# A change to a kernel

A Trainium2 kernel in raw Bass. Each change is traced through the code before it is run; then its result is given, and at the end why.

## The inputs

From the reference program:

~~~python
D_MODEL = 1024
BATCH = 1
SEQ = 1024
DEPTH = 1
DEC_BATCH = 8
DEC_SEQ = 1
PAST_LEN = 1024
PAGE_SIZE = 128
MIX_WIDTH = D_MODEL
HEAD_DIM = 64
CONV_A_WIDTH = MIX_WIDTH // 4
CONV_A_KERNEL = 31
H_DELTA = (3 * MIX_WIDTH) // (8 * HEAD_DIM)
H_FOX = (3 * MIX_WIDTH) // (8 * HEAD_DIM)
DELTA_WIDTH = H_DELTA * HEAD_DIM
FOX_WIDTH = H_FOX * HEAD_DIM
SHORT_CONV = 4
DELTA_CHUNK = 64
Q_BLOCK = 128
FORGET_BIAS_INIT = 2.0
D_FF = ((-(-8 * D_MODEL // 3) + 255) // 256) * 256
SPLITS = [
    CONV_A_WIDTH,
    2 * CONV_A_WIDTH,
    2 * CONV_A_WIDTH + 3 * DELTA_WIDTH,
    2 * CONV_A_WIDTH + 4 * DELTA_WIDTH,
    2 * CONV_A_WIDTH + 4 * DELTA_WIDTH + H_DELTA,
    2 * CONV_A_WIDTH + 4 * DELTA_WIDTH + 2 * H_DELTA,
    2 * CONV_A_WIDTH + 4 * DELTA_WIDTH + 2 * H_DELTA + 3 * FOX_WIDTH,
]
N_IN = SPLITS[-1] + H_FOX
kernel_name = 'hymba_conformer_gdn_fox_step'
~~~

The reference program's inputs, by name, type and shape:

~~~text
x_prompt: float32 [1, 1024, 1024]
x_sample: float32 [8, 1, 1024]
cache_k: float32 [1, 80, 128, 6, 64]
cache_v: float32 [1, 80, 128, 6, 64]
cache_logf: float32 [1, 80, 128, 6]
page_table: int32 [8, 8]
state_conv_a: float32 [1, 8, 30, 256]
state_conv_b: float32 [1, 8, 3, 1152]
state_delta: float32 [1, 8, 6, 64, 64]
w_in: float32 [1, 1024, 3218]
conv_a_w: float32 [1, 31, 256]
conv_a_b: float32 [1, 256]
ln_a_g: float32 [1, 256]
ln_a_b: float32 [1, 256]
conv_b_w: float32 [1, 4, 1152]
a_log: float32 [1, 6]
dt_bias: float32 [1, 6]
norm_b_g: float32 [1, 64]
f_bias: float32 [1, 6]
w_out: float32 [1, 1024, 1024]
g_pre_mix: float32 [1, 1024]
g_post_mix: float32 [1, 1024]
g_pre_ffn: float32 [1, 1024]
g_post_ffn: float32 [1, 1024]
w_gate: float32 [1, 1024, 2816]
w_up: float32 [1, 1024, 2816]
w_down: float32 [1, 2816, 1024]
~~~

## The kernel

This version passes the check below. Parts that the changes do not touch are left out, as marked.

~~~python
from contextlib import ExitStack
import concourse.bass as bass
import numpy as np
from concourse import mybir
F32 = mybir.dt.float32
F32R = mybir.dt.float32r
I32 = mybir.dt.int32
ALU = mybir.AluOpType
ACT = mybir.ActivationFunctionType
AX_X = mybir.AxisListType.X
P = 128
D = 1024
SEQ = 1024
NS = 8
T = SEQ + NS
KD = D // P
# ... lines 17 to 20 left out
HD = 64
H = 6
PAIRS = H // 2
DW = H * HD
# ... lines 25 to 29 left out
NC = SEQ // P
# ... lines 31 to 37 left out
NV = DW + 3 * H
FIRST_TILES = COL_BETA // P
QC_TILES = 2 * DW // P
NPROJ = FIRST_TILES + QC_TILES
T_A, T_GATE, T_QB, T_KB, T_VB, T_Z, T_QC, T_KC = 0, 2, 4, 7, 10, 13, 16, 19
# ... lines 43 to 53 left out
O_PROJ = O_VTOK + 9 * NV * 4 + 24
O_H = O_PROJ + NPROJ * T * 4
O_W = O_H + 2 * KD * T * 4
O_END = 229344
COLS = KD * T * 4
# ... lines 59 to 72 left out
def semaphores(nc, ctx, *names):
    got = [nc.alloc_semaphore(n) for n in names]
    ctx.own.extend(got)
    return got
def constants(nc, m):
    off = O_CONST
# ... lines 79 to 112 left out
    assert off <= O_VTOK, off
def fox_sample_tensors(nc, m):
    at = nc.alloc_sbuf_tensor_at
# ... lines 116 to 121 left out
    off = past + 288
    assert off + 192 + PAIRS * NS * 2 * 4 <= O_END
# ... lines 124 to 129 left out
def first_delta_tensors(nc, m):
    tile = [P, 2 * PAIRS, HD]
    size = 2 * PAIRS * HD * 4
    at = nc.alloc_sbuf_tensor_at
# ... lines 134 to 142 left out
    assert 5 * size <= (T_GATE - T_A) * T * 4
    m.d_far = O_W + 2 * size
    assert 2 * size <= 4096 and 2 * size <= T * 4
def output_weights(nc, m):
    at = nc.alloc_sbuf_tensor_at
    far = O_H + COLS
# ... lines 149 to 152 left out
    assert lo_at[in_first - 1] + 4096 <= O_END and lo_at[KD - 1] + 4096 <= O_H
    assert lo_at[3] + 4096 <= O_FOX
# ... lines 155 to 166 left out
def load_rows(eng, m, c, to, signal):
    for e in range(2):
        src = m.rows_dram[e, :, c].unsqueeze(0).broadcast_to([HD, 2, 2 * PAIRS * HD])
        eng.dma_start(to[e * HD:(e + 1) * HD].rearrange("p k n t -> p k (n t)"), src).then_inc(signal, 16)
# ... lines 171 to 173 left out
class RowNorm:
    def __init__(self, nc, ctx, tag, off):
        at = nc.alloc_sbuf_tensor_at
        self.sums, self.mean, self.root, self.work = [
            at(f"{tag}_{t}", [P, NC + 1], F32, offset=off + n * 64) for n, t in enumerate(("sums", "mean", "root", "work"))]
        self.squared, self.with_eps, self.rooted, self.inverted, self.chain = semaphores(
            nc, ctx, *[f"{tag}_{n}" for n in ("squared", "with_eps", "rooted", "inverted", "chain")])
        self.steps = 0
    def square(self, act, src, junk, c, n):
        act.activation(junk, src, ACT.Square, accum_out=self.sums[0:n, c:c + 1]).then_inc(self.squared, 1)
# ... lines 184 to 228 left out
        at = nc.alloc_sbuf_tensor_at
        self.raw = [at(f"{tag}_raw{s}", [P, KD, P], F32, offset=off + s * 4096) for s in range(2)]
        self.lo = [at(f"{tag}_wlo{s}", [P, KD, P], F32R, offset=off + s * 4096) for s in range(2)]
        self.hi = [at(f"{tag}_whi{s}", [P, KD, P], F32R, offset=off + 8192 + s * 4096) for s in range(2)]
        self.end = off + 16384
def load_norm_rows(nc, m, h_hi, h_lo):
# ... lines 235 to 242 stand in the diff
        w_lo = at("wv_lo", [P, KD, NV], F32R, offset=off + 2 * KD * NV * 4)
        off += 3 * KD * NV * 4
        g_rows = at("ld_g_rows", [P, D], F32, offset=off)
        x = [at(f"ld_x{s}", [P, D], F32, offset=off + 4096 + s * 4096) for s in range(4)]
# ... lines 247 to 250 left out
        assert off + 34048 <= O_H
# ... lines 252 to 254 left out
        ps_t = [ctx.enter_context(nc.psum_tensor(f"ld_ps_t{s}", [P, KD, P], F32)) for s in range(2)]
        ps = ctx.enter_context(nc.psum_tensor("ps_rows", [P, 4, 512], F32))
        (ident_in, g_in, const_in, params_in, gate_cols_in, w_hi_cut, w_lo_cut, scaled, turned, hi_done, lo_done, multiplied, copied,
         cleared, cols_turned, cols_done, warm, next_cut) = semaphores(
             nc, ctx, "ident_in", "ld_g_in", "const_in", "params_in", "wv_gate_cols_in", "wv_hi_cut", "wv_lo_cut", "ld_scaled",
# ... lines 260 to 265 stand in the diff
        HALF_D, HALF_K = D // 2, KD // 2
        w_in = semaphores(nc, ctx, *[f"wv_in{k}" for k in range(KD)])
        w = m.w_in[0].rearrange("(k p) n -> p k n", p=P)
        with nc.Block() as block:
# ... lines 270 to 276 stand in the diff
                sp.dma_start(x[0][:, 0:HALF_D], m.x_prompt[0, 0:P, 0:HALF_D]).then_inc(part_in, 16)
                sp.dma_start(x[0][:, HALF_D:D], m.x_prompt[0, 0:P, HALF_D:D]).then_inc(x_in[0], 16)
                sp.dma_start(g_rows[:], m.g_pre_mix[0:1, :].to_broadcast([P, D])).then_inc(g_in, 16)
                sp.dma_start(m.ident[:], m.tables[0]).then_inc(ident_in, 16)
                sp.dma_start(raw[:, :, DW + H:NV], w[:, :, COL_BETA:COL_QC]).then_inc(gate_cols_in, 16)
# ... lines 282 to 286 left out
                    load(c)
                for s in range(2):
                    sp.dma_start(ring.raw[s][:], w[:, :, s * P:(s + 1) * P]).then_inc(next_in[s], 16)
                sp.wait_ge(const_in, 17 * 16)
            @block.gpsimd
# ... lines 292 to 297 stand in the diff
                    pool.dma_start(rows_a[r:r + KD, :], v.rearrange("l (k p) -> (l k) p", p=P)).then_inc(params_in, 16)
                for v, r in ((m.conv_a_b, CONV_A_B), (m.ln_a_g, LN_G), (m.ln_a_b, LN_B)):
                    pool.dma_start(rows_a[r:r + 2, :], v.rearrange("l (k p) -> (l k) p", p=P)).then_inc(params_in, 16)
                pool.dma_start(rows_a[CONV_A_W:N_COLS_A, :],
                               m.conv_a_w.rearrange("l w (k p) -> (l w k) p", p=P)).then_inc(params_in, 16)
# ... lines 303 to 314 left out
                for n, t in enumerate((m.eye64, m.keep64)):
                    pool.dma_start(t[:], m.tables[9 + n, :, HD:P]).then_inc(const_in, 16)
                pool.wait_ge(cleared, 2)
# ... lines 318 to 320 left out
            def _(act):
                def square(c):
                    n = rows_of(c)
                    act.wait_ge(x_in[c % 4], 16 * (c // 4 + 1))
                    if c >= 3:
                        act.wait_ge(turned, c - 2)
                    norm.square(act, x[c % 4][0:n], xs[c % 3][0:n], c, n)
                    norm.take_root(act, c, c, n)
                def turn(c):
# ... lines 330 to 341 stand in the diff
                    act.wait_ge(w_in[k], 16)
                    act.copy(w_hi[:, k], raw[:, k]).then_inc(w_hi_cut, 1)
                act.wait_ge(part_in, 16)
                act.activation(xs[0][:, 0:HALF_D], x[0][:, 0:HALF_D], ACT.Square, accum_out=norm.work[:, 1:2]).then_inc(
                    part_squared, 1)
# ... lines 347 to 353 left out
                act.copy(h_hi[:, 0:HALF_K, tokens(0)], ps_t[0][:, 0:HALF_K]).then_inc(part_hi, 1)
                cut_high(1)
                act.wait_ge(turned, 1)
                act.copy(h_hi[:, HALF_K:KD, tokens(0)], ps_t[0][:, HALF_K:KD]).then_inc(hi_done, 1)
# ... lines 358 to 364 left out
                for c in range(1, tiles):
                    if c + 1 < tiles:
                        square(c + 1)
                    turn(c)
                    if c >= 2:
# ... lines 370 to 376 stand in the diff
                def scale(c):
                    n = rows_of(c)
                    norm.take_mean(dve, c, n)
                    norm.invert(dve, c, c, n)
                    dve.wait_ge(norm.inverted, c + 1)
                    if c == 0:
                        dve.wait_ge(g_in, 16)
                    dve.scalar_tensor_tensor(out=xs[c % 3][0:n], in0=x[c % 4][0:n], scalar=norm.factor(c, n),
                                             in1=g_rows[0:n], op0=ALU.mult, op1=ALU.mult).then_inc(scaled, 1)
                def turn(c):
                    n = rows_of(c)
# ... lines 388 to 393 stand in the diff
                dve.wait_ge(warm, 1)
                def cut_low(k):
                    dve.wait_ge(w_hi_cut, k + 1)
                    dve.tensor_tensor(w_lo[:, k], raw[:, k], w_hi[:, k].bitcast(F32), ALU.subtract).then_inc(w_lo_cut, 1)
# ... lines 398 to 405 left out
                for cols, signal in ((slice(0, HALF_D), part_scaled), (slice(HALF_D, D), scaled)):
# ... lines 407 to 410 left out
                dve.tensor_tensor(h_lo[:, 0:HALF_K, tokens(0)], ps_t[0][:, 0:HALF_K],
                                  h_hi[:, 0:HALF_K, tokens(0)].bitcast(F32), ALU.subtract).then_inc(part_lo, 1)
                cut_low(1)
                dve.wait_ge(hi_done, 1)
                dve.tensor_tensor(h_lo[:, HALF_K:KD, tokens(0)], ps_t[0][:, HALF_K:KD],
                                  h_hi[:, HALF_K:KD, tokens(0)].bitcast(F32), ALU.subtract).then_inc(lo_done, 1)
                for k in (2, 3):
                    cut_low(k)
                scale(1)
                for k in (4, 5, 6, 7):
                    cut_low(k)
                for c in range(1, tiles):
# ... lines 423 to 428 stand in the diff
                dve.tensor_copy(m.cols_a[:], ps_t[1][:, 0, 0:N_COLS_A]).then_inc(cols_done, 1)
                dve.tensor_copy(m.cols_b[:], ps_t[1][:, 1, 0:N_COLS_B]).then_inc(cols_done, 1)
            @block.tensor
            def _(pe):
                def turn(c):
                    n = rows_of(c)
                    pe.wait_ge(scaled, c + 1)
                    if c >= 2:
                        pe.wait_ge(lo_done, c - 1)
                    for k in range(KD):
                        last = pe.transpose(ps_t[c % 2][:, k, 0:n], xs[c % 3][0:n, k * P:(k + 1) * P], m.ident[0:n, 0:n])
                    last.then_inc(turned, 1)
                def multiply(c, blocks):
                    n = rows_of(c)
                    if c == 0 and blocks[-1] < HALF_K:
                        pe.wait_ge(part_lo, 1)
                    else:
                        pe.wait_ge(lo_done, c + 1)
                    if c >= 4:
                        pe.wait_ge(copied, c - 3)
                    for k in blocks:
                        if c == 0:
                            pe.wait_ge(w_lo_cut, k + 1)
                        hi, lo = h_hi[:, k, tokens(c)], h_lo[:, k, tokens(c)]
                        for i, (a, b) in enumerate(((hi, w_hi), (hi, w_lo), (lo, w_hi))):
                            last = pe.matmul(ps[0:n, c % 4, 0:NV], a, b[:, k], start=(k == 0 and i == 0),
# ... lines 455 to 460 stand in the diff
                pe.wait_ge(ident_in, 16)
                for blocks, ready, signal in ((range(HALF_K), part_scaled, part_turned),
                                              (range(HALF_K, KD), scaled, turned)):
                    pe.wait_ge(ready, 1)
                    for k in blocks:
                        last = pe.transpose(ps_t[0][:, k], xs[0][:, k * P:(k + 1) * P], m.ident[:])
                    last.then_inc(signal, 1)
                multiply(0, range(4))
                multiply(0, (4, 5))
                turn(1)
                multiply(0, (6, 7))
                for c in range(1, tiles):
                    if c + 1 < tiles:
                        turn(c + 1)
                    if c == tiles - 1:
                        pe.wait_ge(params_in, 15 * 16)
                        pe.wait_ge(lo_done, tiles - 1)
# ... lines 478 to 484 stand in the diff
        at = nc.alloc_sbuf_tensor_at
        ring, w_in = begun
        ctx.own.extend(w_in)
        w = m.w_in[0].rearrange("(k p) n -> p k n", p=P)
        order = list(range(T_Z)) + [T_QC + j for j in range(PAIRS)] + [T_KC + j for j in range(PAIRS)] + [
            T_Z + j for j in range(PAIRS)]
        N = len(order)
        column = lambda s: order[s] * P if order[s] < FIRST_TILES else COL_QC + (order[s] - FIRST_TILES) * P
# ... lines 493 to 495 left out
        chunk = lambda c: slice(c * P, (c + 1) * P) if c < NC else slice(T - P, T)
        class Place:
            def __init__(self, start, end):
                self.at, self.end = start, end
            def __call__(self, name, shape):
# ... lines 501 to 505 left out
                assert self.at <= self.end, name
# ... lines 507 to 514 left out
        in_k = Place(of_tile(T_KC), O_H)
# ... lines 516 to 532 left out
        assert in_a.at <= of_tile(T_A) + 4 * 2 * NS * (KA - 1) + 4 * NS * NPAGE * H
# ... lines 534 to 547 left out
        main = [ctx.enter_context(nc.psum_tensor(f"pc_main{s}", [P, NG, 512], F32)) for s in range(2)]
        side = [ctx.enter_context(nc.psum_tensor(f"pc_side{s}", [P, 512], F32)) for s in range(2)]
        (w_hi, w_lo, multiplied, act_out, conv_links, b_conv, b_raw, silu_done, squared, u_done, zeroed, a_conv,
         a_samples, b_samples, states_in, sum_rooted, sum_inverted, a_squared, a_eps, a_rooted,
         a_inverted, a_centred, a_scaled, filled, emptied_dve, emptied_act, chain, stored, a_stored, b_stored) = semaphores(
             nc, ctx, *["pc_" + n for n in (
                 "w_hi", "w_lo", "multiplied", "act_out", "conv_links", "b_conv", "b_raw", "silu_done", "squared", "u_done",
# ... lines 555 to 557 left out
        k_stored = semaphores(nc, ctx, *[f"pc_k_stored{b0}" for b0 in range(2)])
        args, exps, ones, logs, gates_done, later_summed, own_done, k_own_stored, gates_stored, inv_hi, head_cut = semaphores(
            nc, ctx, *["gt_" + n for n in ("args", "exps", "ones", "logs", "done", "later_summed", "own_done", "k_own_stored", "stored", "inv_hi", "head_cut")])
        cum_exps, beta_exp_done = semaphores(nc, ctx, "gt_cum_exps", "gt_beta_exp")
        (first_kept, first_argued, first_decayed, first_scaled, first_q_exp, first_qd, first_lower, first_qk, first_chosen,
         first_t_done) = semaphores(nc, ctx, *["d0_" + n for n in (
# ... lines 564 to 566 left out
        group = lambda g: slice(g * TG, (g + 1) * TG)
# ... lines 568 to 571 left out
        raw_gates = m.vtok[:, :, DW:NV]
# ... lines 573 to 600 left out
        number = {what: n for n, what in enumerate(side_work)}
# ... lines 602 to 610 left out
        with nc.Block() as block:
            @block.sync
            def _(sp):
# ... lines 614 to 619 left out
                sp.dma_start(m.o_v_p[0, 0].rearrange("(c p) h d -> p c (h d)", p=P), m.vtok[:, 0:NC, 0:DW]).then_inc(
                    stored, 16)
                sp.dma_start(m.o_v_s[0, :, 0].rearrange("b h d -> b (h d)"), m.vtok[0:NS, NC, 0:DW]).then_inc(
# ... lines 623 to 631 left out
                sp.wait_ge(multiplied, 21)
# ... lines 633 to 683 left out
            def _(pe):
                def fill(n):
# ... lines 686 to 689 left out
                    if kind == "own_v":
                        for j in range(PAIRS):
                            last = pe.transpose(bank[:, j * NS:(j + 1) * NS], m.vtok[0:NS, NC, j * P:(j + 1) * P],
# ... lines 693 to 768 left out
                    elif kind == "cums":
                        wait_emptied(pe, number["gates",])
                        for n0, table in enumerate((m.block_cumul, m.block_later, m.head_ones)):
# ... lines 772 to 780 left out
                    elif kind == "c_rows":
                        wait_emptied(pe, number["c_sum",])
                        wait_emptied(pe, number["cums",])
                        for n0, t in enumerate((neg_c[:].rearrange("p h t -> p (h t)"), m.cums[:].rearrange("p c n -> p (c n)"),
                                                m.gb[:, 1].rearrange("p c b i -> p (c b i)"))):
                            last = pe.transpose(bank[0:H * NC, n0 * P:(n0 + 1) * P], t, m.ident[:])
                    elif kind == "gram":
                        b, = what
                        wait_emptied(pe, number["spread", 2 * PAIRS - 1, NG - 1])
                        for i in range(PAIRS):
                            for e in range(2):
                                rows, cols = slice(e * HD, (e + 1) * HD), slice(b * HD, (b + 1) * HD)
# ... lines 793 to 810 left out
                for s in range(N):
                    if s > 0:
                        pe.wait_ge(w_lo, s)
                    if s >= 2:
                        wait_taken(pe, s - 2)
                    for k in range(KD):
                        for n, (a, c) in enumerate(((ring.hi, h_hi), (ring.hi, h_lo), (ring.lo, h_hi))):
# ... lines 818 to 820 left out
                        if k == KD - 1:
                            last.then_inc(multiplied, 1)
# ... lines 823 to 825 left out
            def _(act):
                def cut(s):
                    act.wait_ge(w_in[s % 2], 16 * (s // 2 + 1))
                    if s >= 2:
                        act.wait_ge(multiplied, s - 1)
                    act.copy(ring.hi[s % 2][:], ring.raw[s % 2][:]).then_inc(w_hi, 1)
                def take(s):
                    act.wait_ge(multiplied, s + 1)
                    t = order[s]
# ... lines 835 to 884 left out
                for s in range(1, N):
                    if s + 1 < N:
                        act.wait_ge(multiplied, s)
# ... lines 888 to 967 left out
            def _(dve):
# ... lines 969 to 973 left out
                def cut(s):
                    dve.wait_ge(w_hi, s)
                    dve.tensor_tensor(ring.lo[s % 2][:], ring.raw[s % 2][:], ring.hi[s % 2][:].bitcast(F32),
                                      ALU.subtract).then_inc(w_lo, 1)
# ... lines 978 to 995 left out
                def conv(s):
                    j = s - CONV[0]
                    ps, tile = main[s % 2], m.proj[:, T_QB + j]
# ... lines 999 to 1003 left out
                    dve.wait_ge(multiplied, s + 1)
                    dve.tensor_copy(raw_b[:, j], ps[:, 2, SEQ - KB + 1 - 2 * TG:TG]).then_inc(b_raw, 1)
                    link(dve.tensor_scalar(out, ps[:, :, 0:TG], w_b(j, 3), None, ALU.mult))
                    for n, tap in enumerate((2, 1, 0)):
                        back = n + 1
                        dve.scalar_tensor_tensor(out=out[:, 1:NG, 0:back], in0=ps[:, 0:NG - 1, TG - back:TG],
                                                 scalar=w_b(j, tap), in1=out[:, 1:NG, 0:back], op0=ALU.mult, op1=ALU.add)
                        link(dve.scalar_tensor_tensor(out=out[:, :, back:TG], in0=ps[:, :, 0:TG - back],
                                                      scalar=w_b(j, tap), in1=out[:, :, back:TG], op0=ALU.mult,
                                                      op1=ALU.add))
                    last = dve.scalar_tensor_tensor(out=tile[:, SEQ:T], in0=ps[:, 2, SEQ - 2 * TG:TG], scalar=w_b(j, 3),
# ... lines 1015 to 1024 left out
                def lower_inverse(g):
                    bank, n = empty("inv", g), 512 if g < 2 else NS
                    dve.wait_ge(inv_hi, g + 1)
                    cols = slice(g * 512, g * 512 + n)
# ... lines 1029 to 1065 left out
                for s in range(1, N):
# ... lines 1067 to 1092 left out
                    if s == 20:
                        for g in range(NG):
                            bank, n = empty("a_spread", g), 512 if g < 2 else NS
                            cols = slice(g * 512, g * 512 + n)
# ... lines 1097 to 1138 left out
                    elif s in (16, 17):
                        tap_some(4)
                        assert s == 16 or done[0] == 2 * KA, done
# ... lines 1142 to 1167 left out
                    if s == 21:
                        dve.wait_ge(first_scaled, 1)
                        dve.wait_ge(multiplied, s)
# ... lines 1171 to 1182 left out
def delta_rule(nc, m):
    with Phase(nc) as ctx:
        at = nc.alloc_sbuf_tensor_at
        W = 2 * PAIRS * HD
        spaces = [[O_H + KD * T * 4, O_W], [m.d_far, O_TAIL_KV], [m.d_near, O_PROJ + T_QB * T * 4]]
# ... lines 1188 to 1213 left out
        ps = ctx.enter_context(nc.psum_tensor("dl_ps", [P, 8, 512], F32))
        heads = lambda b: ps[:, b, 0:W].rearrange("p (n t) -> p n t", n=2 * PAIRS)
        stage = (4, 5)
        update, out = 6, 7
        half = lambda e: slice(e * HD, (e + 1) * HD)
# ... lines 1219 to 1225 left out
        (state_zero, keep_ready, qd_ready, diff_added, gram_done, rows_done, uw_done, ws_done, s_done,
         o_done, q_spread, q_exp_done, decay_done, u_copied, w_copied, o_copied, q_copied,
         beta_decayed, lt_done, qk_done, ke_done, kd_done, vb_done, v_new_done, s_added, keys_used,
         first_masked, tt_init, q_zeroed, q_high, q_low) = semaphores(nc, ctx, *["dl_" + n for n in names])
        slot_names = ("x_done", "tt_done", "x_copied", "t_added", "t_turned")
        x_done, tt_done, x_copied, t_added, t_turned = [
            semaphores(nc, ctx, *[f"dl_{n}{s}" for s in range(2)]) for n in slot_names]
        keys_in = semaphores(nc, ctx, *[f"dl_keys_in{p}" for p in range(3)])
        scored = semaphores(nc, ctx, *[f"dl_scored{p}" for p in range(3)])
        tokens = lambda c, n: slice(c * P + n // PAIRS * HD, c * P + n // PAIRS * HD + HD)
# ... lines 1236 to 1240 left out
        with nc.Block() as block:
# ... lines 1242 to 1263 left out
            def _(act):
# ... lines 1265 to 1268 left out
                def copy_query(c):
# ... lines 1270 to 1272 left out
                    act.copy(q_rows[:], ps[:, 2 * (c % 2) + 1, 0:DW]).then_inc(q_copied, 1)
# ... lines 1274 to 1291 left out
                def copy_out(c):
                    act.wait_ge(o_done, 2 * c + 2)
                    act.copy(m.yT[:, 2:2 + PAIRS, c * P:(c + 1) * P].rearrange("p i (b t) -> p i b t", b=2),
                             ps[:, out, 0:W].rearrange("p (b i t) -> p i b t", b=2, i=PAIRS)).then_inc(o_copied, 1)
# ... lines 1296 to 1385 left out
            def _(dve):
# ... lines 1387 to 1415 left out
                def new_values(c, b):
# ... lines 1417 to 1421 left out
                    part = ps[:, update, 0:PAIRS * HD].rearrange("p (i d) -> p i d", i=PAIRS)
                    dve.tensor_tensor(v_new[:], u[:, b * PAIRS:(b + 1) * PAIRS], part, ALU.add).then_inc(v_new_done, 1)
                def new_state(c, b):
# ... lines 1425 to 1428 left out
                    for i in range(PAIRS):
                        k = b * PAIRS + i
                        last = dve.scalar_tensor_tensor(out=m.state[:, i], in0=m.state[:, i],
                                                        scalar=m.exps[:, 2, c, k:k + 1],
                                                        in1=ps[:, update, i * HD:(i + 1) * HD], op0=ALU.mult, op1=ALU.add)
                    last.then_inc(s_added, 1)
                grams = ps[:, stage[0]:stage[1] + 1, 0:W].rearrange("p b (i k t) -> p b i k t", i=PAIRS, k=2)
# ... lines 1436 to 1508 left out
            def _(pe):
# ... lines 1510 to 1533 left out
                def spread_query(c):
                    pe.wait_ge(q_low, 1)
                    j, e = divmod(c, 2)
                    pe.matmul(ps[:, 2 * (c % 2) + 1, 0:DW], m.head_hl[:, j, e * HD:e * HD + 1].to_broadcast([P, P]),
                              q_hl[:], start=True, stop=True).then_inc(q_spread, 1)
                def gram(c):
# ... lines 1540 to 1545 left out
                    for n, e in pair_up:
                        i = n % PAIRS
                        into = ps[half(e), stage[n // PAIRS], i * P:(i + 1) * P].rearrange("p (k t) -> p k t", k=2)
                        last = pe.matmul(into, m.proj[half(e), T_KB + i, tokens(c, n)],
                                         m.proj[half(e), T_QB + i:T_KB + i + 1:T_KB - T_QB, tokens(c, n)], start=True,
                                         stop=True)
                    last.then_inc(gram_done, 1)
                def turn_rows(c):
# ... lines 1554 to 1558 left out
                    for bank, t in zip(stage, (T_KB, T_VB)):
                        for n, e in pair_up:
                            last = pe.matmul(heads(bank)[half(e), n], m.proj[half(e), t + n % PAIRS, tokens(c, n)],
# ... lines 1562 to 1574 left out
                def from_state(c, b):
# ... lines 1576 to 1580 left out
                    for i in range(PAIRS):
                        for e in range(2):
                            last = pe.matmul(ps[half(e), update, i * HD:(i + 1) * HD], neg_w[half(e), b * PAIRS + i],
# ... lines 1584 to 1593 left out
                def from_values(c, b):
                    pe.wait_ge(v_new_done, 2 * c + b + 1)
                    for i in range(PAIRS):
                        for e in range(2):
                            last = pe.matmul(ps[half(e), update, i * HD:(i + 1) * HD], kd[c % 2][half(e), b * PAIRS + i],
# ... lines 1599 to 1645 left out
def attend(nc, m):
    with Phase(nc) as ctx:
        at = nc.alloc_sbuf_tensor_at
        off = O_H + KD * T * 4
# ... lines 1650 to 1670 left out
        assert off <= O_H + KD * T * 4 + KD * D * 4 + 4096, off
# ... lines 1672 to 1674 left out
        off = shared
# ... lines 1676 to 1682 left out
        assert off <= O_TAIL_KV, off
        off = O_TAIL_KV + 2 * SEQ * 4
# ... lines 1685 to 1688 left out
        assert off <= O_FOX - 2560, off
        off = O_FOX - 2560
        hl = [put(f"hl{s}", [P, 512], F32R) for s in range(2)]
        sq_last = put("sq_last", [P, PAIRS, P])
        assert off <= O_FOX + 2 * NS * NPAGE * H * 4, off
        assert 2 * ROOM * DW * 4 == 3 * KV_BYTES
# ... lines 1695 to 1698 left out
        assert 3 * KV_BYTES + 4 * NC * P * 4 <= T_Z * T * 4
        ps = ctx.enter_context(nc.psum_tensor("at_ps", [P, 8, 512], F32))
        scores_of = lambda e: ps[:, 2 * e:2 * e + 2].rearrange("p b n -> p (b n)")
        bank_of = lambda n: ps[:, (4, 5, 7)[n % 3]]
        out = ps[:, 6, 0:P]
        half = lambda e: slice(e * HD, (e + 1) * HD)
        flat = lambda t: t.rearrange("p b g h -> p (b g h)")
        last_chunk = slice(T - P, T)
        wide = lambda g: slice(g * 512, (g + 1) * 512)
        (s_done, masked, maxed, exp_done, filled, emptied_dve, emptied_act, pv_done, y_done, p_padded, sample_mixed,
         qkv_copied, inv_done) = semaphores(
# ... lines 1710 to 1712 left out
        (states_in, ab_ready, keys_ready, logf_added, peaked, diag_done, shifted, p_done, den_summed, dx_used, decayed,
         stored, squared, small_ready, rooted, inverted, hl_zeroed, hi_done, chain, topped, den_chain, gated) = semaphores(
             nc, ctx, *["as_" + n for n in (
                 "states_in", "ab_ready", "keys_ready", "logf_added", "peaked", "diag_done", "shifted", "p_done",
                 "den_summed", "dx_used", "decayed", "stored", "squared", "small_ready", "rooted", "inverted", "hl_zeroed",
                 "hi_done", "chain", "topped", "den_chain", "gated")])
        values_in = semaphores(nc, ctx, *[f"as_values_in{s}" for s in range(2)])
        bias_in = [m.first_bias_in] + semaphores(nc, ctx, "at_bias_in1", "at_bias_in2")
# ... lines 1721 to 1757 left out
        for u, (j, i) in enumerate(units):
# ... lines 1759 to 1775 left out
        place = {w: n for n, w in enumerate(items)}
# ... lines 1777 to 1783 left out
        with nc.Block() as block:
            @block.sync
            def _(sp):
                def load_values(n):
                    s, r = PIECES[n]
                    for k, g in enumerate(PARTS[r]):
# ... lines 1790 to 1867 left out
            def _(pe):
# ... lines 1869 to 1880 left out
                def fill(n):
# ... lines 1882 to 1946 left out
                    elif kind == "inv":
                        g = what[1]
                        pe.wait_ge(inverted, 1)
                        for k, c in enumerate(range(4 * g, min(4 * g + 4, NC + 1))):
# ... lines 1951 to 1969 left out
                    elif kind == "values":
# ... lines 1971 to 1976 left out
                        for k, g in enumerate(PARTS[r]):
# ... lines 1978 to 1987 left out
                def values(u):
# ... lines 1989 to 1993 left out
                    for b in range(i + 1):
                        for e in range(2):
                            last = pe.matmul(out[half(e)], m.vtok[:, b, j * P + e * HD:j * P + (e + 1) * HD],
# ... lines 1997 to 2021 left out
            def _(act):
# ... lines 2023 to 2027 left out
                def empty(n):
# ... lines 2029 to 2040 left out
                    elif kind == "o":
                        cols = slice(SEQ + NS // 2 * what[1], SEQ + NS // 2 * (what[1] + 1))
# ... lines 2043 to 2055 left out
                def cut_high(what):
# ... lines 2057 to 2060 left out
                    if what == ("inv", 2):
                        act.copy(hl_of(what)[0:count, 0:NS], bank_of(n)[0:count, P - NS:P]).then_inc(hi_done, 1)
                    else:
                        act.copy(hl_of(what)[0:count], bank_of(n)[0:count]).then_inc(hi_done, 1)
# ... lines 2065 to 2104 left out
            def _(dve):
# ... lines 2106 to 2132 left out
                def empty(n):
# ... lines 2134 to 2174 left out
                    elif kind in HL:
                        dve.wait_ge(hi_done, hl_blocks.index(what) + 1)
# ... lines 2177 to 2239 left out
def mix_and_feed(nc, m):
    with Phase(nc) as ctx:
        at = nc.alloc_sbuf_tensor_at
        tiles = NC + 1
        chunk_at = (NC,) + tuple(range(NC))
        rows_of = lambda c: P if c < NC else NS
        tokens = lambda c: slice(c * P, c * P + rows_of(c))
        rows_at = lambda p: rows_of(chunk_at[p])
        tokens_at = lambda p: tokens(chunk_at[p])
        group = lambda g: slice(g * TG, (g + 1) * TG)
# ... lines 2250 to 2252 left out
        KH = KD // 2
        BLOCK = KH * TH * 4
        STAT = KH * P * 4
        near, next_to, mid, far = O_PROJ, O_PROJ + COLS, O_PROJ + 2 * COLS, O_H + COLS
# ... lines 2257 to 2264 left out
        y_lo = at("mo_y_lo", [P, KD, T], F32R, offset=O_H)
        h2 = at("h2", [P, KD, T], F32, offset=O_H)
        h2_lo = at("h2_lo", [P, KD, T], F32R, offset=O_H)
        o_hi, o_raw, o_lo, o_in, o_hi_cut, o_lo_cut = m.o_hi, m.o_raw, m.o_lo, m.o_in, m.o_hi_cut, m.o_lo_cut
        low, high = slice(0, KH), slice(KH, KD)
        first, second = slice(0, TH), slice(TH, T)
        own_hi = at("h2_own_hi", [P, KD, TH], F32R, offset=next_to)
        own_lo = at("h2_own_lo", [P, KD, TH], F32R, offset=next_to + 2 * BLOCK)
        t1_hi, t3_hi, t4_hi, b22_hi, t2_hi, t2_lo = [
            at(f"h2_{n}", [P, KH, TH], F32R, offset=far + k * BLOCK)
            for k, n in enumerate(("t1_hi", "t3_hi", "t4_hi", "b22_hi", "t2_hi", "t2_lo"))]
# ... lines 2276 to 2279 left out
        raw = [at(f"ff_raw{s}", [P, 2, KD, P], F32, offset=o) for s, o in enumerate((O_CONST + 512, near + 8 * STAT))]
        w_hi = [at(f"ff_w_hi{s}", [P, KH, P], F32R, offset=near + 2 * s * STAT) for s in range(4)]
        w_lo = [at(f"ff_w_lo{s}", [P, KH, P], F32R, offset=near + (2 * s + 1) * STAT) for s in range(4)]
        off = near + 8 * STAT + 8192
# ... lines 2284 to 2287 left out
        assert off + 4 * 2080 <= next_to
# ... lines 2289 to 2293 left out
        assert far + 6 * BLOCK + 8256 <= O_END and mid + 16384 + 8256 <= O_H and 512 + 8192 <= 9472
# ... lines 2295 to 2303 left out
        assert kept + 16512 <= far + 6 * BLOCK
# ... lines 2305 to 2309 left out
        blocks = [[at(f"ff_a{n}_{k}", [P, KH * P], F32, offset=o) for k, o in enumerate(offsets)]
                  for n, offsets in ((11, a11_at), (12, a12_at), (21, a21_at), (22, a22_at))]
        a11, a12, a21, a22 = blocks
        last_hi = [at(f"ff_last_hi{k}", [P, KH * P], F32R, offset=o) for k, o in enumerate(a11_at)]
        last_lo = [at(f"ff_last_lo{k}", [P, KH * P], F32R, offset=o) for k, o in enumerate(a22_at)]
        p_at = [m_at[2], m_at[3], m_at[0], m_at[1], s_at[2], s_at[3], s_at[0], s_at[1]]
        p_hi = [at(f"ff_p_hi{s}", [P, 260], F32R, offset=o) for s, o in enumerate(p_at)]
        p_raw = [at(f"ff_p_raw{s}", [P, 260], F32, offset=o + 2048) for s, o in enumerate(p_at)]
        p_lo = [at(f"ff_p_lo{s}", [P, 260], F32R, offset=o + 2048) for s, o in enumerate(p_at)]
        acc = at("ff_acc", [P, KD, T], F32, offset=O_H)
# ... lines 2320 to 2323 left out
        junk = [at(f"ff_junk{s}", [P, D], F32, offset=o) for s, o in enumerate((a21_at[8], O_VTOK))]
        ff_g = at("ff_g", [P, D], F32, offset=O_VTOK + 4096)
        ps = ctx.enter_context(nc.psum_tensor("mf_ps", [P, 8, 512], F32))
        bank = lambda b: ps[:, b]
# ... lines 2328 to 2377 left out
        (mix_g_in, ff_g_in, y_hi_cut, y_lo_cut, mixed, scaled, x1_done, h_done, turned, h2_done,
         own_hi_cut, own_lo_cut, t13_done, tail_done, t2_done, t4_done, moving_hi, moving_lo, b22_lo_cut) = semaphores(
# ... lines 2380 to 2383 left out
        x_in = semaphores(nc, ctx, *[f"mo_x_in{s}" for s in range(2)])
        x1_stored = semaphores(nc, ctx, *[f"mo_x1_stored{s}" for s in range(2)])
        early_summed = nc.alloc_semaphore("ff_early_summed")
        (sum_ready, w_hi_cut, w_lo_cut, multiplied, s1_done, u2_done, u3_done, c11_gated, c11_hidden, c22_done, c21_done,
         c12_done, gated, hidden, step_hi, step_lo, down_done, added, end_turned, end_scaled, sums_set, summed_pool,
         summed_dve, stored, t_summed, t_stored, s3_done, s2_done, s1_sum_done, s4_done, last_hi_cut, last_lo_cut, copied,
         u3_summed, c22_summed) = semaphores(
# ... lines 2391 to 2396 left out
        w_in = semaphores(nc, ctx, "ff_w_in0", "ff_w_in1")
        hid_stored = semaphores(nc, ctx, "ff_hid_stored0", "ff_hid_stored1")
        step_in = semaphores(nc, ctx, *[f"ff_step_in{s}" for s in range(4)])
        block_in = semaphores(nc, ctx, *[f"ff_block_in{s}" for s in range(8)])
        pass_in = semaphores(nc, ctx, *[f"ff_pass_in{s}" for s in range(8)])
        x1_in = semaphores(nc, ctx, *[f"ff_x1_in{c}" for c in range(tiles)])
# ... lines 2403 to 2421 left out
        with nc.Block() as block:
            @block.sync
            def _(sp):
                def load_x(p):
                    c = chunk_at[p]
                    src = m.x_prompt[0, c * P:(c + 1) * P] if c < NC else m.x_sample[:, 0]
                    sp.dma_start(x[p % 2][0:rows_of(c)], src).then_inc(x_in[p % 2], 16)
# ... lines 2429 to 2493 left out
                sp.wait_ge(multiplied, place[NF - 1, 2] + 1)
                for j in range(2, 2 + LEAD):
                    load_block(j)
                for j in range(2, STEPS):
# ... lines 2498 to 2506 left out
                    elif 46 <= j < 46 + tiles:
                        c = end_order[j - 46]
                        sp.dma_start(x1[c][0:rows_of(c)], m.x1_dram[tokens(c)]).then_inc(x1_in[c], 16)
                for t, c in enumerate(end_order):
# ... lines 2511 to 2521 left out
                    sp.dma_start(out, x1[c][0:rows_of(c)]).then_inc(stored, 16)
# ... lines 2523 to 2592 left out
            def _(act):
# ... lines 2594 to 2603 left out
                def cut_w(q):
# ... lines 2605 to 2610 left out
                    if q >= 4:
                        act.wait_ge(multiplied, q - 3)
                    act.copy(w_hi[q % 4][:], stationary(u, n)).then_inc(w_hi_cut, 1)
                def keep_first(u):
                    act.wait_ge(multiplied, place[u, 1] + 1)
# ... lines 2616 to 2618 left out
                def gate_first(u):
                    i = u // 2
                    act.wait_ge(multiplied, place[u, 2] + 1)
# ... lines 2622 to 2630 left out
                def moving_part(to, src):
                    act.copy(to, src).then_inc(moving_hi, 1)
# ... lines 2633 to 2647 left out
                def copy_first(n):
                    act.wait_ge(added, n + 1)
                    act.copy(c12(n), c11(n)).then_inc(copied, 1)
                def fifth_out(j, n):
                    act.wait_ge(down_done, 4 * j + n + 1)
                    act.copy(in_two(c22(n)), in_banks(n)).then_inc(copied, 1)
# ... lines 2654 to 2751 left out
            def _(dve):
# ... lines 2753 to 2772 left out
                def moving_part(count, to, src, hi):
                    dve.wait_ge(moving_hi, count)
                    dve.tensor_tensor(to, src, hi.bitcast(F32), ALU.subtract).then_inc(moving_lo, 1)
                def fourth(j):
                    dve.tensor_tensor(h2[:, high, j], h2[:, high, j], t2[:, :, j], ALU.subtract).then_inc(t4_done, 1)
                def second_sum(u):
                    dve.wait_ge(multiplied, place[u, 6] + 1)
# ... lines 2780 to 2783 left out
                def third_sum(u):
                    dve.wait_ge(multiplied, place[u, 7] + 1)
# ... lines 2786 to 2789 left out
                def hide_first(u):
                    i = u // 2
                    dve.wait_ge(multiplied, place[u, 2] + 1)
# ... lines 2793 to 2795 left out
                def last_sum(u, n):
                    i = u // 2
                    dve.wait_ge(multiplied, place[u, n] + 1)
# ... lines 2799 to 2855 left out
                def subtract_out(j, n):
# ... lines 2857 to 2859 left out
                    dve.tensor_tensor(part, part, ps[:, n, 0:width_of(j)], ALU.subtract).then_inc(added, 1)
                def product_out(j, n):
# ... lines 2862 to 2864 left out
                    elif product == SECOND:
                        dve.wait_ge(copied, n + 1)
# ... lines 2867 to 2869 left out
                    elif product == FIFTH:
                        dve.wait_ge(copied, KH + n + 1)
# ... lines 2872 to 3019 left out
            def _(pe):
# ... lines 3021 to 3086 left out
                def product(q):
# ... lines 3088 to 3092 left out
                    if u == 0 and n in (6, 7, 5, 4):
# ... lines 3094 to 3100 left out
                        last.then_inc(multiplied, 1)
# ... lines 3102 to 3108 left out
                    last.then_inc(multiplied, 1)
                def wait_out(j, n):
# ... lines 3111 to 3113 left out
                    elif j < WIDE:
                        if before == THIRD:
                            pe.wait_ge(copied, KH + n + 1)
# ... lines 3117 to 3187 left out
def program(nc, m):
    at = nc.alloc_sbuf_tensor_at
# ... lines 3190 to 3193 left out
    m.rows_dram = nc.dram_tensor("delta_rows", [2, 2, NC, 2 * PAIRS * HD], F32).ap()
# ... lines 3195 to 3200 left out
    m.vtok = at("vtok", [P, NC + 1, NV], F32, offset=O_VTOK)
# ... lines 3202 to 3204 left out
    h_hi = at("h_hi", [P, KD, T], F32R, offset=O_H)
    h_lo = at("h_lo", [P, KD, T], F32R, offset=O_H + COLS)
# ... lines 3207 to 3275 left out
~~~

## The check

Each version is built for the chip and then run in the instruction-level simulator with its race detector on. The run must end, and the outputs must be finite and agree with the reference within bounds. A version can fail by a data race, a semaphore race, a deadlock, NaN or inf, wrong values, a read of memory that it has not written, or a refusal by the build. The simulator fills memory that was never written with NaN and refuses most reads of bytes that still belong to an earlier tile.

## Change 1, to the kernel above

~~~diff
--- before.py
+++ after.py
@@ -235,8 +235,10 @@
     with Phase(nc) as ctx:
         at = nc.alloc_sbuf_tensor_at
         tiles = NC + 1
-        rows_of = lambda c: P if c < NC else NS
-        tokens = lambda c: slice(c * P, c * P + rows_of(c))
+        order = [*range(NC - 1), NC, NC - 1]
+        LAST = tiles - 2
+        rows_of = lambda c: P if order[c] < NC else NS
+        tokens = lambda c: slice(order[c] * P, order[c] * P + rows_of(c))
         off = O_PROJ
         raw = at("wv_raw", [P, KD, NV], F32, offset=off)
         w_hi = at("wv_hi", [P, KD, NV], F32R, offset=off + KD * NV * 4)
@@ -260,6 +262,9 @@
              "ld_turned", "ld_hi_done", "ld_lo_done", "rows_multiplied", "rows_copied", "rows_cleared", "cols_turned",
              "cols_done", "ld_warm", "ld_next_cut")
         x_in = semaphores(nc, ctx, *[f"x_in{n}" for n in range(4)])
+        summed, hi_packed, lo_packed = semaphores(nc, ctx, "ld_summed", "ld_hi_packed", "ld_lo_packed")
+        pack = at("ld_pack", [P, KD, 32 + NS], F32R, offset=off + 34048)
+        assert off + 34048 + KD * (32 + NS) * 4 <= O_H
         fill_set, part_in, part_squared, part_summed, part_scaled, part_turned, part_hi, part_lo = semaphores(
             nc, ctx, *["ld_" + n for n in ("fill_set", "part_in", "part_squared", "part_summed", "part_scaled", "part_turned",
                                            "part_hi", "part_lo")])
@@ -270,7 +275,7 @@
             @block.sync
             def _(sp):
                 def load(c):
-                    src = m.x_prompt[0, c * P:(c + 1) * P] if c < NC else m.x_sample[:, 0]
+                    src = m.x_prompt[0, tokens(c)] if order[c] < NC else m.x_sample[:, 0]
                     if c >= 4:
                         sp.wait_ge(scaled, c - 3)
                     sp.dma_start(x[c % 4][0:rows_of(c)], src).then_inc(x_in[c % 4], 16)
@@ -292,6 +297,7 @@
             def _(pool):
                 pool.memset(m.vtok[:, NC], 0.0).then_inc(cleared, 1)
                 pool.memset(m.head_wide[:], 0.0).then_inc(cleared, 1)
+                pool.memset(pack[:].bitcast(F32), 0.0).then_inc(cleared, 1)
                 pool.wait_ge(scaled, 3)
                 for v, r in ((m.g_pre_mix, G_PRE_MIX), (m.g_post_mix, G_POST_MIX), (m.g_pre_ffn, G_PRE_FFN),
                              (m.g_post_ffn, G_POST_FFN)):
@@ -330,12 +336,14 @@
                     n = rows_of(c)
                     act.wait_ge(turned, c + 1)
                     act.copy(h_hi[:, :, tokens(c)], ps_t[c % 2][:, :, 0:n]).then_inc(hi_done, 1)
+                    if c == LAST:
+                        act.wait_ge(cleared, 3)
+                        act.wait_ge(hi_done, c + 1)
+                        act.copy(pack[:, :, 0:NS], h_hi[:, :, tokens(c)].bitcast(F32)).then_inc(hi_packed, 1)
                 def copy_rows(c):
                     n = rows_of(c)
                     act.wait_ge(multiplied, c + 1)
-                    if c == NC:
-                        act.wait_ge(cleared, 1)
-                    act.copy(m.vtok[0:n, c], ps[0:n, c % 4, 0:NV]).then_inc(copied, 1)
+                    act.copy(m.vtok[0:n, order[c]], ps[0:n, c % 4, 0:NV]).then_inc(copied, 1)
                 act.wait_ge(cols_done, 1)
                 act.activation(norm.work[:, 0:1], m.eps[:, 0:1], ACT.Sqrt).then_inc(warm, 1)
                 def cut_high(k):
@@ -370,7 +378,6 @@
                         copy_rows(c - 2)
                 act.wait_ge(next_in[0], 16)
                 act.copy(ring.hi[0][:], ring.raw[0][:]).then_inc(next_cut, 1)
-                copy_rows(tiles - 2)
                 copy_rows(tiles - 1)
             @block.vector
             def _(dve):
@@ -388,6 +395,10 @@
                     dve.wait_ge(hi_done, c + 1)
                     dve.tensor_tensor(h_lo[:, :, tokens(c)], ps_t[c % 2][:, :, 0:n], h_hi[:, :, tokens(c)].bitcast(F32),
                                       ALU.subtract).then_inc(lo_done, 1)
+                    if c == LAST:
+                        dve.wait_ge(lo_done, c + 1)
+                        dve.wait_ge(cleared, 3)
+                        dve.tensor_copy(pack[:, :, 32:32 + NS], h_lo[:, :, tokens(c)].bitcast(F32)).then_inc(lo_packed, 1)
                 dve.memset(fill[:], 1.0).then_inc(fill_set, 1)
                 for n, v in enumerate((RMS_EPS, LN_EPS, 1.0)):
                     dve.memset(m.eps[:, n:n + 1], v).then_inc(cols_done, 1)
@@ -423,6 +434,12 @@
                     if c + 1 < tiles:
                         scale(c + 1)
                     turn(c)
+                dve.wait_ge(multiplied, LAST + 1)
+                dve.wait_ge(cleared, 1)
+                dve.tensor_copy(m.vtok[0:NS, NC], ps[0:NS, LAST % 4, 0:NV]).then_inc(summed, 1)
+                dve.wait_ge(summed, 1)
+                dve.tensor_tensor(m.vtok[0:NS, NC], ps[32:32 + NS, LAST % 4, 0:NV], m.vtok[0:NS, NC], ALU.add).then_inc(
+                    summed, 1)
                 dve.wait_ge(next_cut, 1)
                 dve.tensor_tensor(ring.lo[0][:], ring.raw[0][:], ring.hi[0][:].bitcast(F32), ALU.subtract)
                 dve.wait_ge(cols_turned, 1)
@@ -455,6 +472,16 @@
                                              stop=(k == KD - 1 and i == 2))
                         if k == KD - 1:
                             last.then_inc(multiplied, 1)
+                def multiply_samples(c):
+                    pe.wait_ge(cleared, 3)
+                    pe.wait_ge(hi_packed, 1)
+                    pe.wait_ge(lo_packed, 1)
+                    pe.wait_ge(copied, c - 3)
+                    for k in range(KD):
+                        for i, b in enumerate((w_hi, w_lo)):
+                            last = pe.matmul(ps[0:32 + NS, c % 4, 0:NV], pack[:, k], b[:, k], start=(k == 0 and i == 0),
+                                             stop=(k == KD - 1 and i == 1))
+                    last.then_inc(multiplied, 1)
                 pe.wait_ge(fill_set, 1)
                 for _ in range(14):
                     pe.matmul(ps[:, 3, 0:P], fill[:], fill[:], start=True, stop=True)
@@ -478,7 +505,10 @@
                         pe.transpose(ps_t[1][:, 0, 0:N_COLS_A], rows_a[:], m.ident[0:N_COLS_A, 0:N_COLS_A])
                         pe.transpose(ps_t[1][:, 1, 0:N_COLS_B], rows_b[:], m.ident[0:N_COLS_B, 0:N_COLS_B]).then_inc(
                             cols_turned, 1)
-                    multiply(c, range(KD))
+                    if c == LAST:
+                        multiply_samples(c)
+                    else:
+                        multiply(c, range(KD))
     return ring, next_in
 def project_and_convolve(nc, m, h_hi, h_lo, begun):
     with Phase(nc) as ctx:
~~~

### Trace

1. Hunks in order.
- Hunk 1: `order = [0..6, 8, 7]`, `LAST = 7`; `rows_of` and `tokens` now go by position.
- Hunk 2: semaphores `summed`, `hi_packed`, `lo_packed`; tile `pack` [128, 8, 40] F32R at `off + 34048`.
- Hunk 3: `load` takes its source by `order[c]`.
- Hunk 4: Pool memset of `pack`, third increment of `cleared`.
- Hunk 5: ACT `turn` copies the sample columns of `h_hi` into `pack[:, :, 0:8]`; `copy_rows` writes `vtok[0:n, order[c]]` and loses its `cleared` wait.
- Hunk 6: ACT drops `copy_rows(tiles - 2)`.
- Hunk 7: DVE `turn` copies `h_lo` samples into `pack[:, :, 32:40]`.
- Hunk 8: DVE adds two PSUM row groups into `vtok[0:8, 8]`.
- Hunk 9: PE `multiply_samples`, 16 matmuls into `ps[0:40, 3, 0:402]`.
- Hunk 10: PE calls it at position 7.

2. Indices. Position 0: chunk 0, 128 rows. Position 6: chunk 6, tokens 768:896. Position 7: `order[7] = 8`, 8 rows, tokens 1024:1032, source `x_sample[:, 0]`. Position 8: `order[8] = 7`, 128 rows, tokens 896:1024, source `x_prompt[0, 896:1024]`. All 1032 columns of `h_hi` and `h_lo` are still written once. The norm's columns are per position, and the [128, 9] tiles hold positions 0 to 8. The printed calls pass `c` and `n` consistently; the bodies of `take_mean`, `take_root` and `invert` are left out.

3. Space for `pack`. NV = 384 + 18 = 402; KD*NV*4 = 12864; three of them end at `off` = O_PROJ + 38592. `pack` starts at +72640 and takes 8*40*4 = 1280 bytes, ending at +73920. NPROJ = 16 + 6 = 22, so O_H is O_PROJ + 90816. The new assert holds. Is anything else at that address? The printed old bound `off + 34048` is exactly `g_rows` and `x` (20480) plus 13568 for the tiles in left-out lines. `h_hi` begins at O_H, and `h_lo` at O_H + COLS. No printed tile shares those bytes; the places of `ring` and `fill` are left out.

4. Input slots. `load(7)` waits `scaled >= 4`, so position 3 has left x[3]; `load(8)` waits `scaled >= 5`, so position 4 has left x[0]. Square of position 7 uses xs[1], after `turned >= 5`, so position 4's transpose has finished. Square of position 8 uses xs[2] after `turned >= 6`, position 5. The row counts change which partitions are used, not the slots.

5. Who writes `pack`, and before whom? Pool's memset zeroes all 40 columns, and Pool's first three increments are the three memsets in its program order, with each core serving its share in order, so `cleared >= 3` covers the third and `cleared >= 1` the first. Existing `pool.wait_ge(cleared, 2)` still stands for the first two. ACT waits `cleared >= 3` before columns 0:8, DVE before 32:40. Columns 8:32 remain zero, hence finite rows 8 to 31 of the product.

6. Same-engine reads. ACT writes `h_hi` and reads it next. The Trainium skill's VectorE page says the pipeline drain does not make a same-engine read-after-write safe. ACT has `act.wait_ge(hi_done, c + 1)`: position 0 gives one increment, each later turn one, so at c = 7 the value 8 is this copy's. DVE's `lo_done >= 8` is likewise the subtraction just issued. The early halves signal `part_hi` and `part_lo`, which do not enter these counts. Both dependencies close.

7. PE reads `pack` after `cleared >= 3`, `hi_packed >= 1`, `lo_packed >= 1`. The two packed semaphores have one increment each. `w_hi` and `w_lo` were complete for all k before PE passed position 0's blocks, which wait `w_lo_cut` up to 8. Every operand is ordered.

8. PSUM slot of position 7 is 7 % 4 = 3. Its last user was position 3, copied by ACT; `pe.wait_ge(copied, 4)` covers that. Now that position 7 never increments `copied`, does position 8 miscount? It waits `copied >= 5`, i.e. positions 0 to 4, and slot 0 was last used by position 4. ACT copies 0 to 6 in the loop (c = 2 to 8) and then 8; total is 8. No printed wait asks for 9. DVE reads bank slot 3 while PE writes slot 0 and ACT reads slot 0 or 2: each row of `ps` is 512 fp32 = one bank, so no bank is shared.

9. Matmul legality and values. `pack[:, k]` is 128 by 40, moving operand 402 columns, output 40 partitions by 402 fp32 = 1608 bytes, inside one 2 KiB bank. `start` is set only at k = 0, i = 0; by the PSUM page of the Trainium skill that clears the bits of the bank over both quadrants written, and the 15 later matmuls accumulate. Rows 0:8 hold hi·w_hi + hi·w_lo; rows 32:40 hold lo·w_hi + lo·w_lo. Their sum has the old three terms plus a tiny lo·lo term, which brings it nearer to the exact product. Both dtypes are F32R as before. The memset of zeros goes through an F32 view; zero has the same bits in either format. Whether the builder objects to that producer is not shown by any printed line.

10. DVE's assembly. `multiplied >= 8` is position 7's last matmul: positions 0 to 6 give seven, since the split position 0 increments only at k == 7. `cleared >= 1` orders the vtok memset before the write; that replaces the wait removed from ACT, which no longer touches `vtok[:, 8]`. The first copy increments `summed`, and `dve.wait_ge(summed, 1)` separates it from the add reading the same vtok bytes. In the add, one input is PSUM starting at partition 32, the other SBUF at 0. Only one tensor comes from PSUM, and the quadrant rule concerns two SBUF inputs. In-place add at equal addresses is element by element. Rows 8:128 of `vtok[:, 8]` keep the memset's zeros.

11. Transpose banks. PE's turn(8) into `ps_t[0]` waits `lo_done >= 7`, position 6, the slot's former user. At c = 8 PE waits `lo_done >= 8` before transposing parameters into `ps_t[1]`, where position 7 stood; ACT's copy out of it precedes DVE's subtraction through `hi_done`. The pack copies read SBUF, so they do not prolong the PSUM use.

12. Can it deadlock? PE iteration 6 issues turn(7); iteration 7 issues turn(8), needing `scaled >= 9`. DVE iteration 7 does scale(8) before turn(7); ACT iteration 7 does square(8) before turn(7). Neither needs position 7's product. Then ACT and DVE pack, PE multiplies with `copied >= 4` met in ACT iteration 5. ACT iteration 8 needs `turned >= 9`, issued by PE earlier, then copy_rows(6), `multiplied >= 7`. DVE's wait for 8 comes after turn(8), so PE's multiply(8), needing `lo_done >= 9`, is not blocked. `next_cut` comes from ACT after its loop, `cols_turned` from PE iteration 8. Pool's DMAs wait only `scaled >= 3` and Pool's own `cleared >= 2`. No cycle appears.

13. Names. `ld_summed`, `ld_hi_packed`, `ld_lo_packed` differ from `ld_part_summed` and from the RowNorm names. Three more semaphores in this phase are far fewer than the following phases allocate by themselves.

14. Weighing. No fault appears in the printed lines. The riskiest new access is PE's read of `pack`, assembled by three engines; it closes with `pe.wait_ge(cleared, 3)`, `hi_packed` and `lo_packed`. Next is the vtok add from partitions 32:40, closed by `dve.wait_ge(summed, 1)`. What remains is a left-out placement or a builder rule on the F32 memset. The forecast is a pass.

Verdict before the run: it passes the check (chance of passing: 86 in 100).

### Result

The version passed the check.

## Why change 1 passed

A near version failed with a data race:

~~~text
PsumBankConflict: PSUM bank conflict (core 0): DVE READ(ld_ps_t1) and the earlier Activation READ(ld_ps_t1) both use PSUM bank 2, partitions 0-31, and nothing orders them: the earlier instruction is Activation instruction #43 and engine DVE is only synchronized with Activation instructions through #42.
Prior Instruction I-302 : ACT TensorCopy wait:S[rows_cleared]>=3 out=[dt.float32r@ld_pack_136_set:[[320, 128], [40, 8], [1, 8]]] in=[dt.float32@ld_ps_t1_set:[[1024, 128], [128, 8], [1, 8]]]  update:S[ld_hi_packed]++1
[cut]
~~~

From that version to this one:

~~~diff
--- before.py
+++ after.py
@@ -339,5 +339,6 @@
                     if c == LAST:
                         act.wait_ge(cleared, 3)
-                        act.copy(pack[:, :, 0:NS], ps_t[c % 2][:, :, 0:n]).then_inc(hi_packed, 1)
+                        act.wait_ge(hi_done, c + 1)
+                        act.copy(pack[:, :, 0:NS], h_hi[:, :, tokens(c)].bitcast(F32)).then_inc(hi_packed, 1)
                 def copy_rows(c):
                     n = rows_of(c)
@@ -396,7 +397,7 @@
                                       ALU.subtract).then_inc(lo_done, 1)
                     if c == LAST:
-                        dve.wait_ge(hi_packed, 1)
-                        dve.tensor_tensor(pack[:, :, 32:32 + NS], ps_t[c % 2][:, :, 0:n], pack[:, :, 0:NS].bitcast(F32),
-                                          ALU.subtract).then_inc(lo_packed, 1)
+                        dve.wait_ge(lo_done, c + 1)
+                        dve.wait_ge(cleared, 3)
+                        dve.tensor_copy(pack[:, :, 32:32 + NS], h_lo[:, :, tokens(c)].bitcast(F32)).then_inc(lo_packed, 1)
                 dve.memset(fill[:], 1.0).then_inc(fill_set, 1)
                 for n, v in enumerate((RMS_EPS, LN_EPS, 1.0)):
~~~

The place most easily broken is position 7's use of `ps_t[1]`. ACT copies it into `h_hi` and DVE then subtracts from it after `dve.wait_ge(hi_done, c + 1)`, value 8. That wait covers ACT's instructions only through the copy that increments `hi_done`.

In the near version ACT issued a second read of the same banks, `act.copy(pack[:, :, 0:NS], ps_t[c % 2][:, :, 0:n])`, signalling only `hi_packed`. The message fits: I-302 reads `ld_ps_t1` as Activation instruction #43, while DVE is synchronized only through #42. The DVE instruction is cut off; it is likely the `h_lo` subtraction, since the later pack subtraction waited `hi_packed`.

The deciding rule is in the message and in the Trainium skill's PSUM page: two engines may not use one bank and quadrant unordered, reads against reads included.

This version takes the high part from SBUF, `h_hi[:, :, tokens(c)].bitcast(F32)`, after `act.wait_ge(hi_done, c + 1)`, so the pack copy no longer touches PSUM. DVE's pack copy likewise reads `h_lo` after `lo_done`. The near version's extra DVE read came after that increment, so PE's `pe.wait_ge(lo_done, tiles - 1)` did not cover it; PE's earlier `pe.wait_ge(lo_packed, 1)` in `multiply_samples` did, so the parameter transposes into `ps_t[1]` were no second fault.

On a chip. No chip run of this version is shown, and a pass in the simulator leaves that open.

The trace in hindsight. The forecast was right. Step 11 decided it: ACT's copy precedes DVE's subtraction through `hi_done`, and "The pack copies read SBUF, so they do not prolong the PSUM use." Step 6 closed the same-engine reads which that choice creates, with `hi_done` and `lo_done` at 8. Step 14 ranked the `pack` read first, though the near fault lay in the PSUM reads. Recounted: `pack` ends at +73920, below 90816; `copied` totals 8. Step 13's semaphore headroom was a guess, and steps 2 and 3 leaned on left-out norm bodies, `ring` and `fill`. The pass settles the doubt about the builder taking an F32 memset of F32R bytes, and the doubt about left-out placements as far as the checker sees them.

To carry over. When a change adds another reader of a PSUM tile, check that every other engine's access to the same bank and quadrant is ordered before or after the new read, for example by a wait on the new read's own increment, or take the data from the SBUF copy after a wait on its producer.
